# A change to a kernel

A Trainium2 kernel in Tile. Each change is traced through the code before it is run; then its result is given, and at the end why.

## The inputs

From the reference program:

~~~python
D_MODEL = 1024
BATCH = 1
SEQ = 256
DEPTH = 2
GRID_W = 64
CTX_LEN = 256
N_MOD = 9
D_FF = 2816
CONV_CH = D_MODEL
CONV_K = 31
DN_DK = 128
DN_DV = 128
DN_HEADS = D_MODEL // 128
DN_HK = DN_HEADS * DN_DK
DN_HV = DN_HEADS * DN_DV
SHORT_K = 3
CHUNK = 64
EPS = 1e-6
O_CONV = 0
O_QKV = O_CONV + 2 * CONV_CH
O_Z = O_QKV + 2 * DN_HK + DN_HV
O_AB = O_Z + DN_HV
O_GATE = O_AB + 4 * DN_HEADS
N_IN = O_GATE + 2 * D_MODEL
kernel_name = "hybrid_conformer_gdn_prefix_dit"
_drawn_inputs = setup_inputs
def setup_inputs(seed: int = 0) -> dict:
    key = jax.random.key(seed)
    ks = jax.random.split(key, 32)
    def nrm(k, shape, scale=1.0):
        return scale * jax.random.normal(k, shape, jnp.float32)
    dt = jnp.exp(jax.random.uniform(ks[20], (DEPTH, 2, DN_HEADS), jnp.float32, math.log(1e-3), math.log(1e-1)))
    return {
        "x": nrm(ks[0], (BATCH, SEQ, D_MODEL)),
        "c": nrm(ks[1], (BATCH, D_MODEL)),
        "ctx": nrm(ks[2], (BATCH, CTX_LEN, D_MODEL)),
        "c_ctx": nrm(ks[3], (D_MODEL,)),
        "ada_w": nrm(ks[4], (DEPTH, D_MODEL, N_MOD * D_MODEL), 0.5 * D_MODEL ** -0.5),
        "ada_b": nrm(ks[5], (DEPTH, N_MOD * D_MODEL), 0.02),
        "ffn1_norm": 1.0 + nrm(ks[6], (DEPTH, D_MODEL), 0.1),
        "ffn1_w13": nrm(ks[7], (DEPTH, D_MODEL, 2 * D_FF), D_MODEL ** -0.5),
        "ffn1_w2": nrm(ks[8], (DEPTH, D_FF, D_MODEL), D_FF ** -0.5),
        "mix_norm": 1.0 + nrm(ks[9], (DEPTH, D_MODEL), 0.1),
        "w_in": nrm(ks[10], (DEPTH, D_MODEL, N_IN), D_MODEL ** -0.5),
        "conv_dw": nrm(ks[11], (DEPTH, CONV_K, CONV_CH), CONV_K ** -0.5),
        "conv_dw_b": nrm(ks[12], (DEPTH, CONV_CH), 0.02),
        "conv_ln_g": 1.0 + nrm(ks[13], (DEPTH, CONV_CH), 0.1),
        "conv_ln_b": nrm(ks[14], (DEPTH, CONV_CH), 0.02),
        "conv_proj": nrm(ks[15], (DEPTH, CONV_CH, D_MODEL), CONV_CH ** -0.5),
        "dn_short": nrm(ks[16], (DEPTH, SHORT_K, 2 * DN_HK + DN_HV), SHORT_K ** -0.5),
        "dn_a_log": jnp.log(jax.random.uniform(ks[17], (DEPTH, 2, DN_HEADS), jnp.float32, 1.0, 16.0)),
        "dn_dt_bias": dt + jnp.log(-jnp.expm1(-dt)),
        "dn_onorm": 1.0 + nrm(ks[18], (DEPTH, DN_DV), 0.1),
        "dn_proj": nrm(ks[19], (DEPTH, DN_HV, D_MODEL), DN_HV ** -0.5),
        "w_out": nrm(ks[21], (DEPTH, D_MODEL, D_MODEL), D_MODEL ** -0.5),
        "ffn2_norm": 1.0 + nrm(ks[22], (DEPTH, D_MODEL), 0.1),
        "ffn2_w13": nrm(ks[23], (DEPTH, D_MODEL, 2 * D_FF), D_MODEL ** -0.5),
        "ffn2_w2": nrm(ks[24], (DEPTH, D_FF, D_MODEL), D_FF ** -0.5),
        "final_norm": 1.0 + nrm(ks[25], (D_MODEL,), 0.1),
    }
def setup_inputs(seed=0):
    import zlib
    import numpy as np
    out = dict(_drawn_inputs(seed))
    spreads = {}
    factors = {'ctx': 3.493,
     'c_ctx': 5.927,
     'conv_dw_b': 8.0,
     'conv_ln_g': 3.167,
     'conv_ln_b': 8.0,
     'dn_onorm': 3.675,
     'ffn2_norm': 2.708}
    for name, (base, spread) in spreads.items():
        noise = np.random.default_rng([zlib.crc32(name.encode()), seed]).standard_normal(out[name].shape)
        drawn = base * np.exp(spread * noise) if base else spread * noise
        out[name] = __import__('jax').numpy.asarray(drawn.astype(out[name].dtype))
    for name, factor in factors.items():
        out[name] = (out[name] * factor).astype(out[name].dtype)
    return out
~~~

## The kernel

This version passes the check below. Parts that the changes do not touch are left out, as marked.

~~~python
from contextlib import ExitStack
from itertools import chain
from types import SimpleNamespace
import numpy as np
import concourse.bacc as _bacc
import concourse.bass as bass
from concourse import bass_utils, mybir
from concourse.masks import make_identity, make_lower_triangular, make_upper_triangular
from concourse.tile import TileContext
F32 = mybir.dt.float32
F32R = mybir.dt.float32r
AF = mybir.ActivationFunctionType
ALU = mybir.AluOpType
PSUM = bass.MemoryType.PSUM
DRAM = bass.MemoryType.DRAM
D, KT, DFF, FT, H = 1024, 8, 2816, 22, 8
T = 512
EPS = 1e-6
FULL = slice(0, T)
STREAM = (slice(0, 256), slice(256, 512))
PLAN = ((0, 2, 3, 4, 4, 5, 6, 7, 9, 11, 15, 15, 16, 16), (13, 14, 15, 16, 17, 18, 24, 24, 24, 24, 24, 24, 24, 24))
MERGE = ((19, 1), (28, 2))
CP = (1000, 0)
def blk(b):
    return slice(32 * b, 32 * b + 32)
class Rows(list):
    def __getitem__(self, i):
        return list.__getitem__(self, i[1])[i[0], i[2]] if isinstance(i, tuple) else list.__getitem__(self, i)
class Net:
    def __init__(self, ctx, tc, a, out):
        self.tc, self.nc, self.a, self.out = tc, tc.nc, a, out
        nc = tc.nc
        pool = lambda name, bufs, **kw: ctx.enter_context(tc.tile_pool(name=name, bufs=bufs, **kw))
# ... lines 34 to 36 left out
        self.rawp = pool("rawp", 3)
# ... lines 38 to 45 left out
        cst = lambda name, n=128: self.cp.tile([128, n], F32, name=name)
        self.ident = cst("ident")
        make_identity(nc, self.ident)
        self.ones = cst("ones")
        nc.vector.memset(self.ones, 1.0)
        self.mhalf = cst("mhalf", 16)
        nc.vector.memset(self.mhalf, -0.5)
# ... lines 53 to 61 left out
    def left(self, name, bufs=1):
        return self.tc.tile_pool(name=name, bufs=bufs, side="left", reuse_waits="tile")
    def right(self, name, bufs=1):
        return self.tc.tile_pool(name=name, bufs=bufs, side="right", reuse_waits="tile")
    def psm(self):
        return self.pm.tile([128, 512], F32, tag="pm", name="pm")
    def psx(self):
        return self.px.tile([128, 512], F32, tag="px", name="px")
    def w512(self, name):
        return self.wk.tile([128, 512], F32, tag="w512", name=name, bufs=4)
    def background(self):
        self.credit += self.rate
        while self.bg and self.credit >= 1:
            self.credit -= 1
            self.bg.pop(0)()
    def beside(self, jobs, calls):
        self.bg, self.rate, self.credit = jobs, len(jobs) / calls, 0.0
    def split(self, hi, lo, x):
        nc = self.nc
        nc.scalar.activation(out=hi, in_=x, func=AF.Copy)
        nc.vector.tensor_tensor(out=lo, in0=x, in1=hi.bitcast(F32), op=ALU.subtract)
    def weights(self, src, nk, pool=None):
        nc = self.nc
        raw = self.rawp.tile([128, 8, 128], F32, tag="raw", name="raw")
        nc.sync.dma_start(out=raw[:, :nk, :], in_=src.rearrange("(k p) m -> p k m", p=128))
        kw = dict(bufs=4) if pool else {}
        hi, lo = ((pool or self.wp).tile([128, 8, 128], F32R, tag=t, name=t, **kw) for t in ("whi", "wlo"))
        with self.tc.high_priority():
            self.split(hi[:, :nk, :], lo[:, :nk, :], raw[:, :nk, :])
        self.background()
        return hi, lo
    def column(self, src, col):
        nk, k0, out = src.shape[0] // 128, 0, []
        for g in ([8] if nk == 8 else [8, 7, 7]):
            out.append((self.weights(src[k0 * 128:(k0 + g) * 128, col:col + 128], g), k0, g))
            k0 += g
        return out
    def mm3(self, ps, w, x, tok, n=None):
        nc = self.nc
        n = n or w[-1][1] + w[-1][2]
        for (wh, wl), k0, g in w:
            for j in range(g):
                k = k0 + j
                for p, (u, v) in enumerate(((wh, x[0]), (wh, x[1]), (wl, x[0]))):
                    nc.tensor.matmul(ps, lhsT=u[:, j, :], rhs=v[:, k, tok], start=k == 0 and p == 0, stop=k == n - 1 and p == 2)
    def project(self, src, col, x, tok):
        ps = self.psm()
        w = self.column(src, col)
        self.mm3(ps[:, tok], w, x, tok)
        return ps
    def project_halves(self, specs, x, after=None):
        ps = [self.psm() for _ in specs]
        ws = [self.column(src, col) for src, col in specs]
        for s, st in enumerate(STREAM):
            for p, w in zip(ps, ws):
                self.mm3(p[:, st], w, x, st)
            if after:
                after(s, ps)
        return ps
    def rows_to_cols(self, pieces, name, bufs=None):
        nc = self.nc
        tot = sum(p.shape[0] // 128 for p in pieces)
        rows = self.w512("rows")[:, :128]
        r = 0
        for p in pieces:
            m = p.shape[0] // 128
            self.small.dma_start(out=rows[r:r + m, :], in_=p.rearrange("(r c) -> r c", c=128))
            r += m
        ps = self.psx()
        nc.tensor.transpose(ps[:, :tot], rows[:tot, :], self.ident[:tot, :tot])
        cols = self.vp.tile([128, tot], F32, tag=name, name=name, **({} if bufs is None else dict(bufs=bufs))) if bufs != 0 else self.w512(name)[:, :tot]
        nc.vector.tensor_copy(out=cols, in_=ps[:, :tot])
        return cols
    def start(self, pool):
        nc, a = self.nc, self.a
        self.h = self.hp.tile([128, KT, T], F32, tag="h", name="h")
        xs, ss = [], self.sp.tile([128, 4], F32, tag="ss", name="ss", bufs=1)
        for t in range(4):
            src = (a["ctx"], a["x"])[t // 2][0]
            x = pool.tile([128, 1024], F32, tag="tok", name="xtok")
            nc.scalar.dma_start(out=x, in_=src[(t % 2) * 128:(t % 2) * 128 + 128, :])
            xs.append(x)
        self.decay, self.dtb = (self.cp.tile([128, 2, 2, 8], F32, name=n) for n in ("decay", "dtb"))
        flat = lambda t: t.rearrange("p l d h -> p (l d h)")
        for t, src in ((self.decay, "dn_a_log"), (self.dtb, "dn_dt_bias")):
            nc.sync.dma_start(out=flat(t), in_=a[src].rearrange("l d h -> (l d h)").partition_broadcast(128))
        nc.scalar.activation(out=flat(self.decay), in_=flat(self.decay), func=AF.Exp)
        nc.vector.tensor_scalar(out=flat(self.decay), in0=flat(self.decay), scalar1=-1.0, scalar2=None, op0=ALU.mult)
        g = self.rows_to_cols([a["c_ctx"], a["c"][0], a["final_norm"]], "gcols", 1)
        self.final = g[:, 16:24]
        self.sc = self.cp.tile([128, 8, 32], F32, name="sc")
        nc.vector.memset(self.sc, 0.0)
        nc.scalar.activation(out=self.sc[:, :, 0:2].rearrange("p k s -> p s k"),
                             in_=g[:, 0:16].rearrange("p (s k) -> p s k", s=2), func=AF.Silu)
        for t, x in enumerate(xs):
            junk = pool.tile([128, 1024], F32, tag="junk", name="junk", bufs=1)
            nc.scalar.activation(out=junk, in_=x, func=AF.Square, accum_out=ss[:, t:t + 1])
            for q in range(2):
                ps = self.psx()
                for j in range(4):
                    k = q * 4 + j
                    nc.tensor.transpose(ps[:, j * 128:(j + 1) * 128], x[:, k * 128:(k + 1) * 128], self.ident)
                nc.vector.tensor_copy(out=self.h[:, q * 4:q * 4 + 4, t * 128:(t + 1) * 128],
                                      in_=ps.rearrange("p (j t) -> p j t", j=4))
        return self.token_pow(ss, D)
    def layer(self, l):
        nc, a, vp = self.nc, self.a, self.vp
        y = SimpleNamespace(l=l)
        v = self.rows_to_cols([a[n][l] for n in ("ffn1_norm", "mix_norm", "ffn2_norm", "conv_dw_b", "conv_ln_g",
                                                 "conv_ln_b", "dn_onorm", "ada_b")], "v1")
        y.gn = [v[:, 0:8], v[:, 8:16], v[:, 16:24]]
        y.dwb, y.lng, y.lnb, y.onorm, y.adab = v[:, 24:32], v[:, 32:40], v[:, 40:48], v[:, 48:49], v[:, 49:121]
        y.mods = vp.tile([128, 9, 8, 2], F32, tag="mods", name="mods")
        y.nA = vp.tile([128, 3, 8, 2], F32, tag="nA", name="nA")
        y.gate = vp.tile([128, 3, 8, 2], F32, tag="gate", name="gate")
        return y
    def mixer_vectors(self, y):
        nc, a, vp = self.nc, self.a, self.vp
        y.dns = self.rows_to_cols([a["dn_short"][y.l].rearrange("t c -> (t c)")], "dns", 1)
        dw = a["conv_dw"][y.l]
        y.cdw = vp.tile([128, 31, 8], F32, tag="cdw", name="cdw", bufs=1)
        for t0, nt in ((0, 16), (16, 15)):
            c = self.rows_to_cols([dw[t0:t0 + nt].rearrange("t c -> (t c)")], "cdwp", 0)
            nc.vector.tensor_scalar(out=y.cdw[:, t0:t0 + nt, :].rearrange("p t k -> p (t k)"), in0=c, scalar1=0.5,
                                    scalar2=None, op0=ALU.mult)
    def modulation(self, y, mods, ps, k0, n, src):
        nc = self.nc
        sb = self.w512("adas")[:, :n]
        nc.scalar.activation(out=sb, in_=ps[:, :n], func=AF.Copy)
        pt = self.psx()
        for j in range(n // 128):
            nc.tensor.transpose(pt[:, j * 128:(j + 1) * 128], sb[:, j * 128:(j + 1) * 128], self.ident)
        v = src(pt[:, :n])
        g, nj = v.shape[1], v.shape[2]
        for i in range(g):
            m, r = (mods[0], i) if len(mods) == 1 else (mods[i], 0)
            ks = slice(k0 + r * nj, k0 + (r + 1) * nj)
            b = y.adab[:, m * 8 + ks.start:m * 8 + ks.stop]
            nc.vector.tensor_tensor(out=y.mods[:, m, ks], in0=v[:, i], in1=b.unsqueeze(2).to_broadcast([128, nj, 2]), op=ALU.add)
        for m in mods:
            q, r = divmod(m, 3)
            n = nj if len(mods) > 1 else g * nj
            ks = slice(k0, k0 + n)
            if r == 1:
                nc.vector.scalar_tensor_tensor(out=y.nA[:, q, ks], in0=y.mods[:, m, ks], scalar=1.0,
                                               in1=y.gn[q][:, ks].unsqueeze(2).to_broadcast([128, n, 2]), op0=ALU.add, op1=ALU.mult)
            if r == 2:
                nc.vector.tensor_scalar(out=y.gate[:, q, ks], in0=y.mods[:, m, ks], scalar1=0.5, scalar2=None, op0=ALU.mult)
    def ada_now(self, y, part, pool):
        nc = self.nc
        w = self.a["ada_w"][y.l]
        ps = self.psx()
        for k in (0, 4):
            for m in range(2):
                c0 = m * 1024 + part * 256
                wt = pool.tile([128, 4, 256], F32, tag="adaw", name="adaw", bufs=10)
                nc.sync.dma_start(out=wt, in_=w[k * 128:(k + 4) * 128, c0:c0 + 256].rearrange("(k p) c -> p k c", p=128))
                for i in range(4):
                    for j in range(2):
                        g = 2 * m + j
                        nc.tensor.matmul(ps[32 * g:32 * g + 32, :128], lhsT=self.sc[:, k + i, :], rhs=wt[:, i, j * 128:(j + 1) * 128],
                                         start=k + i == 0, stop=k + i == 7, tile_position=(0, 32 * g))
        return lambda: self.modulation(y, (0, 1), ps, 2 * part, 128, lambda pt: pt.rearrange("p (g j r) -> p g j r", g=2, j=2)[:, :, :, 0:2])
    def ada(self, y, mods):
        nc = self.nc
        w = self.a["ada_w"][y.l]
        def job(m, r, k, st):
            wt = self.rawp.tile([128, 2, 512], F32, tag="raw", name="adaw")
            c0 = m * 1024 + r * 512
            nc.sync.dma_start(out=wt, in_=w[k * 128:(k + 2) * 128, c0:c0 + 512].rearrange("(k p) c -> p k c", p=128))
            if k == 0:
                st.acc = self.bgp.tile([128, 2, 512], F32, tag="aacc", name="aacc")
            for j in range(2):
                for s in range(2):
                    c = self.sc[:, k + j, s:s + 1]
                    if k + j == 0:
                        nc.vector.tensor_scalar(out=st.acc[:, s], in0=wt[:, j], scalar1=c, scalar2=None, op0=ALU.mult)
                    else:
                        nc.vector.scalar_tensor_tensor(out=st.acc[:, s], in0=wt[:, j], scalar=c, in1=st.acc[:, s], op0=ALU.mult, op1=ALU.add)
            if k == 6:
                if r == 0:
                    st.ps = self.psx()
                for s in range(2):
                    g = 2 * s + r
                    nc.tensor.matmul(st.ps[32 * g:32 * g + 32, :], lhsT=self.ones[:, :32], rhs=st.acc[:, s],
                                     start=True, stop=True, tile_position=(0, 32 * g))
                if r == 1:
                    self.modulation(y, (m,), st.ps, 0, 512, lambda pt: pt.rearrange("p (j s g r) -> p g j s r", j=4, s=2, g=2)[:, :, :, :, 0])
        jobs = []
        for m in mods:
            st = SimpleNamespace()
            jobs += [lambda m=m, r=r, k=k, st=st: job(m, r, k, st) for r in range(2) for k in (0, 2, 4, 6)]
        return jobs
    def sums(self):
        self.all = self.wk.tile([128, 512], F32, tag="acc", name="acc", bufs=1)
        self.acc = [self.all[:, st] for st in STREAM]
    def sq_add(self, m, s):
        nc = self.nc
        if m == 0:
            nc.scalar.activation(out=self.acc[s], in_=self.h[:, 0, STREAM[s]], func=AF.Square)
            return
        t = self.wk.tile([128, 256], F32, tag="sq", name="sq", bufs=2)
        nc.scalar.activation(out=t, in_=self.h[:, m, STREAM[s]], func=AF.Square)
        nc.vector.tensor_tensor(out=self.acc[s], in0=self.acc[s], in1=t, op=ALU.add)
    def token_rstd(self, acc, count, ps=None):
        nc = self.nc
        nt = acc.shape[-1] // 128
        ps = ps or self.psx()
        for t in range(nt):
            nc.tensor.matmul(ps[:, t:t + 1], lhsT=acc[:, t * 128:(t + 1) * 128], rhs=self.ones[:, 0:1], start=True, stop=True)
        return self.token_pow(ps[:, :nt], count)
    def token_pow(self, ss, count):
        nc = self.nc
        nt = ss.shape[-1]
        ms = self.sp.tile([128, 4], F32, tag="ms", name="ms")
        nc.vector.tensor_scalar(out=ms[:, :nt], in0=ss, scalar1=1.0 / count, scalar2=EPS, op0=ALU.mult, op1=ALU.add)
        rs = self.sp.tile([128, 4], F32, tag="rs", name="rs")
        nc.gpsimd.tensor_tensor(out=rs[:, :nt], in0=ms[:, :nt], in1=self.mhalf[:, :nt], op=ALU.pow)
        return rs[:, :nt]
    def spread(self, rs):
        bc = self.psx()
        for t in range(rs.shape[-1]):
            self.nc.tensor.matmul(bc[:, t * 128:(t + 1) * 128], lhsT=rs[:, t:t + 1].to_broadcast([128, 128]), rhs=self.ident,
                                  start=True, stop=True)
        return bc
    def rstd(self, acc, count):
        return self.spread(self.token_rstd(acc, count))
    def open_norm(self):
        self.np_ctx = ExitStack()
        pool = self.np_ctx.enter_context(self.right("np"))
        self.n = (pool.tile([128, KT, T], F32R, name="nh"), pool.tile([128, KT, T], F32R, name="nl"))
    def norm(self, y, q, s, bc=None, ks=range(KT)):
        nc = self.nc
        nh, nl = self.n
        st = STREAM[s]
        bc = bc if bc is not None else self.rstd(self.acc[s], D)[:, :256]
        for k in ks:
            t1 = self.wk.tile([128, 256], F32, tag="t1", name="t1", bufs=3)
            nc.vector.scalar_tensor_tensor(out=t1, in0=self.h[:, k, st], scalar=y.nA[:, q, k, s:s + 1], in1=bc,
                                           op0=ALU.mult, op1=ALU.mult)
            B = y.mods[:, 3 * q, k, s:s + 1]
            nc.scalar.activation(out=nh[:, k, st], in_=t1, func=AF.Identity, bias=B)
            nc.vector.scalar_tensor_tensor(out=nl[:, k, st], in0=t1, scalar=B, in1=nh[:, k, st].bitcast(F32),
                                           op0=ALU.add, op1=ALU.subtract)
    def update_h(self, y, q, ps, m, s):
        st = STREAM[s]
        self.nc.vector.scalar_tensor_tensor(out=self.h[:, m, st], in0=ps[:, st], scalar=y.gate[:, q, m, s:s + 1],
                                            in1=self.h[:, m, st], op0=ALU.mult, op1=ALU.add)
        self.sq_add(m, s)
    def residual(self, y, q, w, x, streams, nxt, group):
        tok = FULL if len(streams) == 2 else STREAM[1]
        last = KT - group if len(streams) == 2 else KT
        self.sums()
        for m in range(last):
            ps = self.project(w, m * 128, x, tok)
            for s in streams:
                self.update_h(y, q, ps, m, s)
            if not nxt:
                self.out_tile(m)
        if nxt:
            self.open_norm()
        if last == KT:
            if nxt:
                self.norm(*nxt, 1)
            return
        def after(s, ps):
            for m in range(last, KT):
                self.update_h(y, q, ps[m - last], m, s)
            if nxt:
                self.norm(*nxt, s)
        self.project_halves([(w, m * 128) for m in range(last, KT)], x, after)
    def ffn(self, y, q, streams, nxt, jobs, ahead=()):
        nc = self.nc
        name = "ffn1" if q == 0 else "ffn2"
        w13, w2 = self.a[name + "_w13"][y.l], self.a[name + "_w2"][y.l]
        tok = FULL if len(streams) == 2 else STREAM[1]
        x, xctx = self.n, self.np_ctx
        self.beside(jobs, 64)
        with self.left("gp") as gp, self.left("bgp") as self.bgp:
            gh = gp.tile([128, FT, T], F32R, name="gh")
            gl = gp.tile([128, FT, T], F32R, name="gl")
            ahead = list(ahead)
            if len(streams) == 2 and not ahead:
                ahead = self.project_halves([(w13, 0), (w13, DFF), (w13, 128)], x)
            for f in range(FT):
                pa = ahead.pop(0) if ahead else self.project(w13, f * 128, x, tok)
                pb = ahead.pop(0) if ahead else self.project(w13, DFF + f * 128, x, tok)
                t = self.w512("silu")[:, tok]
                nc.scalar.activation(out=t, in_=pa[:, tok], func=AF.Silu)
                nc.vector.tensor_tensor(out=t, in0=t, in1=pb[:, tok], op=ALU.mult)
                self.split(gh[:, f, tok], gl[:, f, tok], t)
            xctx.close()
            self.residual(y, q, w2, (gh, gl), streams, nxt, 1)
    def short_conv(self, y, ps, m, tok, outs):
        nc = self.nc
        w = [y.dns[:, j * 24 + m:j * 24 + m + 1] for j in range(3)]
        t = self.w512("sconv")
        d3 = t[:, tok].rearrange("p (s t) -> p s t", t=256)
        x = ps[:, tok].rearrange("p (s t) -> p s t", t=256)
        nc.scalar.activation(out=t[:, tok], in_=ps[:, tok], func=AF.Copy, scale=w[1])
        nc.vector.scalar_tensor_tensor(out=d3[:, :, 1:], in0=x[:, :, :255], scalar=w[0], in1=d3[:, :, 1:], op0=ALU.mult, op1=ALU.add)
        nc.vector.scalar_tensor_tensor(out=d3[:, :, :255], in0=x[:, :, 1:], scalar=w[2], in1=d3[:, :, :255], op0=ALU.mult, op1=ALU.add)
        for out, o in outs or [(t[:, tok], tok)]:
            nc.scalar.activation(out=out, in_=t[:, o], func=AF.Silu)
        return t
    def cols(self, name):
        return self.sp.tile([128, 2, 4, 8], F32, tag="tk_" + name, name=name, bufs=1)
    def decays(self, y, ps):
        nc, sp = self.nc, self.sp
        flat = lambda x: x.rearrange("p d t h -> p (d t h)")
        ab = self.w512("ab")
        nc.vector.tensor_copy(out=ab[:32, :], in_=ps[:32, :])
        pt = self.psx()
        for t in range(4):
            nc.tensor.transpose(pt[:, t * 32:(t + 1) * 32], ab[:32, t * 128:(t + 1) * 128], self.ident[:32, :32])
        pv = pt[:, :128].rearrange("p (t x d h) -> p x d t h", t=4, x=2, d=2)
        x, g, e = self.cols("x"), self.cols("g"), self.cols("e")
        y.beta = self.cols("beta")
        nc.vector.tensor_tensor(out=x, in0=pv[:, 0], in1=self.dtb[:, y.l].unsqueeze(2).to_broadcast([128, 2, 4, 8]), op=ALU.add)
        for d in range(2):
            nc.scalar.activation(out=y.beta[:, d], in_=pv[:, 1, d], func=AF.Tanh, scale=0.5)
        nc.vector.tensor_scalar(out=flat(y.beta), in0=flat(y.beta), scalar1=0.5, scalar2=0.5, op0=ALU.mult, op1=ALU.add)
        nc.vector.scalar_tensor_tensor(out=flat(e), in0=flat(x), scalar=-1.0, in1=flat(x), op0=ALU.mult, op1=ALU.min)
        nc.scalar.activation(out=flat(e), in_=flat(e), func=AF.Exp)
        nc.scalar.activation(out=flat(e), in_=flat(e), func=AF.Ln, bias=self.ones[:, 0:1])
        nc.vector.scalar_tensor_tensor(out=flat(x), in0=flat(x), scalar=0.0, in1=flat(e), op0=ALU.max, op1=ALU.add)
        nc.vector.tensor_tensor(out=g, in0=x, in1=self.decay[:, y.l].unsqueeze(2).to_broadcast([128, 2, 4, 8]), op=ALU.mult)
        yield
        pg = self.psx()
        for d in range(2):
            nc.tensor.matmul(pg[:, d * 32:(d + 1) * 32], lhsT=self.tri[d], rhs=flat(g)[:, d * 32:(d + 1) * 32], start=True, stop=True)
        nc.tensor.matmul(pg[:, 64:128], lhsT=self.ones, rhs=flat(g), start=True, stop=True)
        y.gc = gc = x
        gl, y.egc, y.egl, y.kd = e, self.cols("egc"), self.cols("egl"), self.cols("kd")
        nc.vector.tensor_copy(out=flat(gc), in_=pg[:, :64])
        nc.vector.tensor_copy(out=flat(gl), in_=pg[:, 64:128])
        nc.scalar.activation(out=flat(y.egc), in_=flat(gc), func=AF.Exp)
        nc.scalar.activation(out=flat(y.egl), in_=flat(gl), func=AF.Exp)
        nc.vector.tensor_tensor(out=flat(gl), in0=flat(gl), in1=flat(gc), op=ALU.subtract)
        nc.scalar.activation(out=flat(y.kd), in_=flat(gl), func=AF.Exp)
        yield
        y.rows = []
        for j, v in enumerate((gc, y.egc)):
            ps = self.psx()
            nc.tensor.transpose(ps[:64, :128], flat(v), self.ident)
            sb = self.w512("gr")[:64, :128]
            nc.vector.tensor_copy(out=sb, in_=ps[:64, :128])
            dr = self.dp.tile([64, 128], F32, name=f"grow{y.l}{j}")
            nc.sync.dma_start(out=dr, in_=sb)
            y.rows.append(dr)
    def decay_matrices(self, y, R):
        nc = self.nc
# ... lines 414 to 426 left out
    def inverse_norms(self, y, ss):
# ... lines 428 to 432 left out
        else:
            nc.vector.tensor_copy(out=sb[:64, :256], in_=ss[:64, :256])
            nc.vector.tensor_copy(out=sb[:, 256:], in_=ss[:, 256:])
        pt = self.psx()
        r, u = self.cols("r"), self.cols("g")
        y.rk, y.rq = r[:, 0], r[:, 1]
        for t in range(4):
            np_ = 128 if both or t >= 2 else 64
            nc.tensor.transpose(pt[:, t * 128:t * 128 + np_], sb[:np_, t * 128:(t + 1) * 128], self.ident[:np_, :np_])
        pv = pt.rearrange("p (t x q r) -> p x t q r", t=4, x=2, q=2)
        if not both:
            nc.vector.memset(u[:, 1, 0:2], 1.0)
        for x_, (s1, s2) in enumerate(((1.0, EPS), (128.0, 128.0 * EPS))):
            t0 = 0 if both or x_ == 0 else 2
            for q in range(2):
                nc.vector.tensor_scalar(out=u[:, x_, t0:, q * 4:q * 4 + 4], in0=pv[:, x_, t0:, q, 0:4],
                                        scalar1=s1, scalar2=s2, op0=ALU.mult, op1=ALU.add)
        flat = lambda x: x.rearrange("p d t h -> p (d t h)")
        w = self.cols("e")
        r, u, w = flat(r), flat(u), flat(w)
# ... lines 453 to 458 left out
        y.nb, y.ns = self.cols("nb"), self.cols("ns")
        two = lambda x: x.rearrange("p d t h -> p d (t h)")
        nc.vector.tensor_tensor(out=y.beta, in0=y.beta, in1=rkb, op=ALU.mult)
        nc.vector.scalar_tensor_tensor(out=two(y.nb), in0=two(y.beta), scalar=-1.0, in1=two(rkb), op0=ALU.mult, op1=ALU.mult)
        nc.vector.tensor_tensor(out=y.ns, in0=y.nb, in1=y.egc, op=ALU.mult)
    def gram(self, y, R, K, Q, pool, psp):
        nc = self.nc
        for t in range(4):
# ... lines 467 to 469 left out
            if need_q:
                pt = pool.tile([128, 2, 8, 128], F32, tag="m8", name="pt")
            for h2 in range(4):
                ps = self.psx()
                for j in range(2):
                    h = h2 * 2 + j
# ... lines 476 to 480 left out
                for x in ((1, 0) if need_q else (0,)):
                    src = ps[:, x * 256:x * 256 + 256].rearrange("p (h i) -> p h i", h=2).unsqueeze(1).to_broadcast([128, 2, 2, 128])
                    nc.vector.tensor_tensor(out=pt[:, :, hs, :] if x else e, in0=src, in1=e, op=ALU.mult)
            if need_q:
                nc.sync.dma_start(out=psp[t], in_=pt.rearrange("p d h i -> p (d h i)"))
    def solve(self, y, R, pool):
        nc = self.nc
        dv = nc.vector
        m8 = lambda name: pool.tile([128, 2, 32, 32], F32, tag="m8", name=name)
        nbu = self.sp.tile([128, 2, 32], F32, tag="nbu", name="nbu", bufs=1)
        dv.transpose(out=nbu.rearrange("p d i -> p (d i)"), in_=y.nb.rearrange("p d t h -> p (d t h)"))
        G = m8("G")
# ... lines 493 to 497 left out
        M = m8("M")
# ... lines 499 to 502 left out
        X = m8("X")
        nc.gpsimd.memset(X, 0.0)
        dv.memset(X.rearrange("p d a b -> p d (a b)")[:, :, 0:1024:33], 1.0)
        for k in range(31):
            r, c = 31 - k, k + 1
            tmp = [pool.tile([128, 256], F32, tag=f"tmp{d}", name="tmp", bufs=1)[:, :r * c].rearrange("p (r c) -> p r c", r=r)
# ... lines 509 to 514 left out
        XT = m8("XT")
# ... lines 516 to 518 left out
    def merge_blocks(self, y, R, X, XT, pool, xpool, beside):
        nc = self.nc
        dv = nc.vector
        XN = xpool.tile([128, 32, 64], F32, name="XN")
        XB = xpool.tile([128, 2, 32, 32], F32, name="XB")
# ... lines 524 to 531 left out
        Y = pool.tile([128, 32, 64], F32, tag="m8", name="Y")
        nbf = y.nb.rearrange("p d t h -> p (d t h)")
        bm = self.sp.tile([128, 2, 32], F32, tag="bm", name="bm", bufs=1)
        for d in range(2):
# ... lines 536 to 539 left out
            nc.gpsimd.tensor_copy(out=bm[hs, 1], in_=nbf[hs, d * 32:(d + 1) * 32])
        at = lambda d, u: (R[u // 16], d, (u % 16) // 8, u % 8)
        def Rb(d, u, p, c):
            r, d, t, h = at(d, u)
            return r[p, d, t, h, c]
        pairs = ((0, 0, 1), (0, 2, 3), (1, 1, 0), (1, 3, 2))
        for g in range(2):
            py = self.psx()
            for v in range(16):
                u = g * 16 + v
# ... lines 550 to 555 left out
        for g in range(2):
            px, pn = self.psx(), self.psx()
            for v in range(16):
                u = g * 16 + v
# ... lines 560 to 580 left out
        for g in range(4):
            py = self.psx()
            for v in range(8):
                u = g * 8 + v
                for d in range(2):
                    F, S = half[d], half[1 - d]
# ... lines 587 to 592 left out
        for g in range(4):
            px = self.psx()
            for v in range(8):
                u = g * 8 + v
                for d in range(2):
                    F, S = half[d], half[1 - d]
# ... lines 599 to 601 left out
            for d in range(2):
                F, S = half[d], half[1 - d]
                nc.scalar.activation(out=R[g // 2][F, d, g % 2, :, S], in_=px[F, :].rearrange("p (v j) -> p v j", j=64), func=AF.Copy)
    def scan(self, y, S, R, K, qsp, V, o, psp, pool, beside):
        nc = self.nc
        tile = lambda name, bufs: pool.tile([128, 4, 128], F32, tag=name, name=name, bufs=bufs)
        four = lambda p: p.rearrange("p (h k) -> p h k", h=4)
        jobs = []
        for st in range(2):
            for step in range(2):
                for q, d in ((0, 0), (0, 1), (1, 0), (1, 1)):
                    tt = step if d == 0 else 1 - step
                    jobs.append(SimpleNamespace(st=st, q=q, d=d, tt=tt, t=2 * st + tt, step=step, tok=slice(tt * 128, (tt + 1) * 128),
                                                hs=slice(q * 4, q * 4 + 4), first=st == 0 and step == 0, last=st == 1 and step == 1,
                                                need_o=y.l == 0 or st == 1))
        def prepare(g):
            g.bv = tile("bv", 4)
            nc.vector.tensor_tensor(out=g.bv, in0=four(V[:, g.t, g.q * 512:g.q * 512 + 512]),
                                    in1=y.beta[:, g.d, g.t, g.hs].unsqueeze(2).to_broadcast([128, 4, 128]), op=ALU.mult)
        def load(g):
            if not g.last:
                g.kd = tile("kd", 2)
                pk = self.psx()
                for j in range(4):
                    nc.tensor.transpose(pk[:, j * 128:(j + 1) * 128], K[g.st][:, g.q * 4 + j, g.tok], self.ident)
# ... lines 627 to 629 left out
            if g.need_o:
                g.pt = tile("pt", 2)
                nc.sync.dma_start(out=g.pt.rearrange("p h i -> p (h i)"), in_=psp[g.t][:, g.d * 1024 + g.q * 512:g.d * 1024 + g.q * 512 + 512])
                if not g.first:
                    g.qt, q = tile("qt", 2), tile("q", 1)
# ... lines 635 to 639 left out
        def residue(g):
            if g.first:
                return
            p = self.psm()
            for j in range(4):
                h = g.q * 4 + j
                nc.tensor.matmul(p[:, j * 128:(j + 1) * 128], lhsT=K[g.st][:, h, g.tok], rhs=S[g.d][:, h, :], start=True, stop=True)
            for j in range(4):
                h = g.q * 4 + j
                nc.vector.scalar_tensor_tensor(out=g.bv[:, j, :], in0=p[:, j * 128:(j + 1) * 128], scalar=y.ns[:, g.d, g.t, h:h + 1],
                                               in1=g.bv[:, j, :], op0=ALU.mult, op1=ALU.add)
        def values(g):
            p = self.psm()
            for j in range(4):
                nc.tensor.matmul(p[:, j * 128:(j + 1) * 128], lhsT=R[g.st][:, g.d, g.tt, g.q * 4 + j, :], rhs=g.bv[:, j, :], start=True, stop=True)
            g.vn = g.bv
            nc.scalar.activation(out=g.vn, in_=four(p), func=AF.Copy)
        def update(g):
            if not g.last:
                p = self.psx()
                for j in range(4):
                    nc.tensor.matmul(p[:, j * 128:(j + 1) * 128], lhsT=g.kd[:, j, :], rhs=g.vn[:, j, :], start=True, stop=True)
            if g.need_o:
                po = self.psx()
                for j in range(4):
                    c = po[:, j * 128:(j + 1) * 128]
                    if not g.first:
                        nc.tensor.matmul(c, lhsT=g.qt[:, j, :], rhs=S[g.d][:, g.q * 4 + j, :], start=True, stop=False)
                    nc.tensor.matmul(c, lhsT=g.pt[:, j, :], rhs=g.vn[:, j, :], start=g.first, stop=True)
                if g.step == 0:
                    nc.scalar.activation(out=o[:, g.t, g.hs, :], in_=four(po), func=AF.Copy)
# ... lines 671 to 686 left out
    def conv(self, y, glu, ysp, ysum, pool, tok):
        nc = self.nc
        ctx = tok.start == 0
        for k in range(KT):
            x = pool.tile([128, 8, 94], F32, tag="cx", name="cx")
# ... lines 692 to 703 left out
            o = pool.tile([128, 512], F32, tag="cy", name="cy")
# ... lines 705 to 716 left out
    def conv_norm(self, y, ysp, ysum, tok, tile, yh, yl):
        nc = self.nc
        pm = self.psx()
        nc.tensor.matmul(pm[:, tok], lhsT=self.ones, rhs=ysum[:, tok], start=True, stop=True)
        mean = tile("h", 6, "mean", F32)[:, tok]
        nc.vector.tensor_scalar(out=mean, in0=pm[:, tok], scalar1=1.0 / D, scalar2=None, op0=ALU.mult)
        acc, ts = ysum[:, tok], []
        for k in range(KT):
            if k % 4 == 0:
                yield
            t = tile("l", k, "yc", F32)[:, tok]
            ts.append(t)
            nc.sync.dma_start(out=t, in_=ysp[k][:, tok])
            nc.vector.tensor_tensor(out=t, in0=t, in1=mean, op=ALU.subtract)
            if k == 0:
                nc.scalar.activation(out=acc, in_=t, func=AF.Square)
            else:
                q = self.w512("ysq")[:, tok]
                nc.scalar.activation(out=q, in_=t, func=AF.Square)
                nc.vector.tensor_tensor(out=acc, in0=acc, in1=q, op=ALU.add)
        yield
        bc = self.rstd(acc, D)
        r = tile("h", 7, "yr", F32)[:, tok]
        nc.scalar.activation(out=r, in_=bc[:, :tok.stop - tok.start], func=AF.Copy)
        for k in range(KT):
# ... lines 742 to 745 left out
            nc.scalar.activation(out=t, in_=t, func=AF.Silu, bias=y.lnb[:, k:k + 1])
            yh.append(tile("h", k, "yh", F32R))
            yl.append(tile("l", k, "yl", F32R))
            self.split(yh[k][:, tok], yl[k][:, tok], t)
        yield
    def out_norm(self, y, o, s, zsp, oh, ol):
        nc = self.nc
        st, ts = STREAM[s], slice(2 * s, 2 * s + 2)
        so = self.sp.tile([128, 2, 8], F32, tag="so", name="so")
        for q in range(2):
            hs = slice(4 * q, 4 * q + 4)
            for tt in range(2):
                for h in range(4 * q, 4 * q + 4):
                    sq = self.wk.tile([128, 256], F32, tag="sq", name="osq", bufs=2)[:, :128]
# ... lines 760 to 767 left out
            for h in range(4 * q, 4 * q + 4):
                z = self.wk.tile([128, 256], F32, tag="t1", name="z", bufs=3)
                nc.sync.dma_start(out=z, in_=zsp[h][:, st])
                ps = self.psx()
                for tt in range(2):
                    nc.tensor.transpose(ps[:, tt * 128:(tt + 1) * 128], o[:, 2 * s + tt, h, :], self.ident)
                nc.vector.scalar_tensor_tensor(out=z, in0=ps[:, :256], scalar=y.onorm, in1=z, op0=ALU.mult, op1=ALU.mult)
                self.split(oh[:, h, st], ol[:, h, st], z)
    def mixer(self, y, nxt):
# ... lines 777 to 780 left out
        dram = lambda name, cols: self.dp.tile([128, cols], F32, name=f"{name}_{l}")
# ... lines 782 to 786 left out
        stacks = {n: ExitStack() for n in ("conv", "k", "m8", "q", "xn", "o", "post", "scan", "oh", "m")}
        opn = lambda n, side, bufs=1: stacks[n].enter_context(side(n, bufs))
        kp = opn("k", self.left)
        R = [kp.tile([128, 2, 2, 8, 128], F32, name=f"R{s}") for s in range(2)]
        K = [kp.tile([128, 8, 256], F32, name=f"K{s}") for s in range(2)]
        m8 = opn("m8", self.left, 2)
        qp = opn("q", self.left)
        Q = [qp.tile([128, 8, 256], F32, name=f"Q{s}") for s in range(2)]
# ... lines 795 to 805 left out
        nc.sync.dma_start(out=hsp, in_=self.h.rearrange("p k t -> p (k t)"))
        ss = self.psx()
        def sums(r, sq4, sqs):
            for g, tk in enumerate(sqs):
                nc.tensor.matmul(ss[32 * g:32 * g + 32, tk], lhsT=self.sel[:, 31 - r:63 - r], rhs=sq4[:, g, tk],
                                 start=r == 0, stop=r == 3, tile_position=(0, 32 * g))
        wait = []
        for r in range(4):
            sq4 = m8.tile([128, 4, 512], F32, tag="m8", name="sq4")
            sqs = []
            for kq, h in ((0, r), (0, r + 4), (1, r), (1, r + 4)):
# ... lines 817 to 821 left out
                for v, st in outs:
                    nc.scalar.activation(out=sq4[:, len(sqs), st], in_=v, func=AF.Square)
                sqs.append(tk)
                if len(sqs) == 2 and wait:
                    sums(*wait.pop())
            wait.append((r, sq4, sqs))
        def gate(dst, col, fn, sc, k):
            ps = self.project(w_in, col + k * 128, x, tok)
            t_ = self.w512("gz")
            nc.scalar.activation(out=t_[:, tok], in_=ps[:, tok], func=fn, scale=sc)
            nc.scalar.dma_start(out=dst[k][:, tok], in_=t_[:, tok])
        def value(h):
            ps = self.project(w_in, 4096 + h * 128, x, FULL)
            late.append((h, self.short_conv(y, ps, 16 + h, FULL, None)))
            if len(late) > 2:
                v_tokens(*late.pop(0))
        def v_tokens(h, vt):
            pt = self.psx()
            for t in range(4):
                nc.tensor.transpose(pt[:, t * 128:(t + 1) * 128], vt[:, t * 128:(t + 1) * 128], self.ident)
            if h == 0:
                V.append(self.hp.tile([128, 4, 1024], F32, tag="h", name="V"))
            nc.scalar.activation(out=V[0][:, :, h * 128:(h + 1) * 128], in_=pt.rearrange("p (t c) -> p t c", t=4), func=AF.Copy)
        V, late = [], []
        todo = [lambda args=(dst, col, fn, sc, k): gate(*args)
                for dst, col, fn, sc in ((zsp, 5120, AF.Silu, 1.0), (asp, 6176, AF.Tanh, 0.5), (bsp, 7200, AF.Tanh, 0.5))
                for k in range(KT)] + [lambda h=h: value(h) for h in range(H)]
        def some(n):
            for _ in range(min(n, len(todo))):
                todo.pop(0)()
# ... lines 852 to 858 left out
        X, XT = self.solve(y, R, m8)
        before, every = MERGE[l]
        some(before - 2)
        points = iter(range(12))
        self.merge_blocks(y, R, X, XT, m8, opn("xn", self.left), lambda: some(next(points) % every == 0))
        some(len(todo))
        for args in late:
            v_tokens(*args)
        ysum = self.wk.tile([128, 512], F32, tag="acc", name="ysum", bufs=1)
        with self.tc.high_priority(offset=CP[l]):
# ... lines 869 to 873 left out
        o = opn("o", self.right).tile([128, 4, 8, 128], F32, name="o")
        post = opn("post", self.right)
        ytile = lambda part, k, name, dt: post.tile([128, T], dt, tag=f"{part}{k}", name=name)
        yh, yl = Rows(), Rows()
        spool = opn("scan", self.right)
        S = [spool.tile([128, 8, 128], F32, name=f"S{d}") for d in range(2)]
        def load(src, name):
            t_ = self.w512(name)
            nc.sync.dma_start(out=t_[:, tok], in_=src[:, tok])
            return t_[:, tok]
        oh, ol, mh, ml = [None] * 4
        def branch(m, gate, w, parts, last):
            g, other = load(gate[m], "g"), load(msp[m], "other") if last else None
            ps = self.project(w[l], m * 128, parts, tok)
            nc.vector.scalar_tensor_tensor(out=g, in0=g, scalar=1.0, in1=ps[:, tok], op0=ALU.add, op1=ALU.mult)
            if last:
                nc.vector.tensor_tensor(out=g, in0=g, in1=other, op=ALU.add)
                self.split(mh[:, m, tok], ml[:, m, tok], g)
            else:
                nc.sync.dma_start(out=msp[m][:, tok], in_=g)
        norm = self.conv_norm(y, ysp, ysum, tok, ytile, yh, yl)
        step = lambda: next(norm)
        conv = [lambda m=m: branch(m, asp, a["conv_proj"], (yh, yl), l == 1) for m in range(KT)]
        dn = [lambda m=m: branch(m, bsp, a["dn_proj"], (oh, ol), l == 0) for m in range(KT)]
        beside = {}
        for i, f in zip(PLAN[l], [step] * 6 + conv):
            beside.setdefault(i, []).append(f)
        self.scan(y, S, R, K, qsp, V[0], o, psp, spool, beside)
        stacks["scan"].close()
        stacks["k"].close()
        self.h = self.hp.tile([128, KT, T], F32, tag="h", name="h")
        nc.sync.dma_start(out=self.h.rearrange("p k t -> p (k t)"), in_=hsp)
        op, mpool = opn("oh", self.left), opn("m", self.left)
        oh, ol = (op.tile([128, KT, T], F32R, name=nm) for nm in ("oh", "ol"))
        mh, ml = (mpool.tile([128, KT, T], F32R, name=nm) for nm in ("mh", "ml"))
# ... lines 909 to 918 left out
    def out_tile(self, m):
        nc = self.nc
        if m == 0:
            self.last = [[self.psx() for _ in range(2)] for _ in range(2)]
        o = self.wk.tile([128, 256], F32, tag="t1", name="fin", bufs=3)
        nc.vector.tensor_scalar(out=o, in0=self.h[:, m, STREAM[1]], scalar1=self.final[:, m:m + 1], scalar2=None, op0=ALU.mult)
        for t in range(2):
            nc.tensor.transpose(self.last[t][m // 4][:, m % 4 * 128:m % 4 * 128 + 128], o[:, t * 128:(t + 1) * 128], self.ident)
    def finish(self):
        nc = self.nc
        rs = self.token_rstd(self.acc[1], D, self.psm())
        for t in range(2):
            for g in range(2):
                y = self.w512("fin")
                if g:
                    nc.vector.tensor_scalar(out=y, in0=self.last[t][g], scalar1=rs[:, t:t + 1], scalar2=None, op0=ALU.mult)
                else:
                    nc.scalar.activation(out=y, in_=self.last[t][g], func=AF.Copy, scale=rs[:, t:t + 1])
                (nc.sync, nc.scalar)[g].dma_start(out=self.out[0, t * 128:(t + 1) * 128, g * 512:(g + 1) * 512], in_=y)
def build(ctx, tc, a, out):
    net = Net(ctx, tc, a, out)
    with net.left("start", 4) as pool:
# ... lines 941 to 950 left out
        def product(i, part):
            ks = slice(2 * part, 2 * part + 2)
            net.mm3(first[i], [([w[:, ks] for w in ws[i]], 2 * part, 2)], net.n, FULL, 8)
        for part in range(4):
            c = (0, DFF, 128, DFF + 128)[part]
            ws.append(net.weights(w13[:, c:c + 128], 8, pool))
            for k in (2 * part, 2 * part + 1):
                for s in range(2):
# ... lines 959 to 967 left out
    def vectors(y, jobs):
        return jobs[:12] + [lambda: net.mixer_vectors(y)] + jobs[12:]
    net.ffn(y[0], 0, (0, 1), (y[0], 1), vectors(y[0], net.ada(y[0], range(2, 9))), first)
    net.mixer(y[0], (y[0], 2))
# ... lines 972 to 977 left out
ORDER = ("x", "c", "ctx", "c_ctx", "ada_w", "ada_b", "ffn1_norm", "ffn1_w13", "ffn1_w2", "mix_norm", "w_in", "conv_dw",
         "conv_dw_b", "conv_ln_g", "conv_ln_b", "conv_proj", "dn_short", "dn_a_log", "dn_dt_bias", "dn_onorm", "dn_proj",
         "w_out", "ffn2_norm", "ffn2_w13", "ffn2_w2", "final_norm")
def kernel(**inputs):
    arrays = {n: np.ascontiguousarray(np.asarray(inputs[n])) for n in ORDER}
    nc = _bacc.Bacc("TRN2", target_bir_lowering=False, num_devices=1)
    aps = {n: nc.dram_tensor(n + "_in", v.shape, mybir.dt.from_np(v.dtype), kind="ExternalInput").ap()
           for n, v in arrays.items()}
    out = nc.dram_tensor("out_0_dram", arrays["x"].shape, F32, kind="ExternalOutput").ap()
    with TileContext(nc) as tc:
        with ExitStack() as ctx:
            build(ctx, tc, aps, out)
    r = bass_utils.run_bass_kernel_spmd(nc, [{n + "_in": v for n, v in arrays.items()}], core_ids=[0])
    return r.results[0]["out_0_dram"]
~~~

## The check

Each version is built for the chip and then run in the instruction-level simulator with its race detector on. The run must end, and the outputs must be finite and agree with the reference within bounds. A version can fail by a data race, a semaphore race, a deadlock, NaN or inf, wrong values, a read of memory that it has not written, or a refusal by the build. The simulator fills memory that was never written with NaN and refuses most reads of bytes that still belong to an earlier tile. Tile gives a tile its slot at its first write; tiles of one tag take their slots in the order in which the code first writes them, while other ready work may be reordered; a deadlock over slots is found when the kernel is built.

## Change 1, to the kernel above

~~~diff
--- before.py
+++ after.py
@@ -230,7 +230,8 @@
             c0 = m * 1024 + r * 512
             nc.sync.dma_start(out=wt, in_=w[k * 128:(k + 2) * 128, c0:c0 + 512].rearrange("(k p) c -> p k c", p=128))
             if k == 0:
-                st.acc = self.bgp.tile([128, 2, 512], F32, tag="aacc", name="aacc")
+                st.acc = self.bgp.tile([128, 2, 512], F32, tag="aacc", name="aacc", bufs=2)
+                st.accs.append(st.acc)
             for j in range(2):
                 for s in range(2):
                     c = self.sc[:, k + j, s:s + 1]
@@ -238,18 +239,15 @@
                         nc.vector.tensor_scalar(out=st.acc[:, s], in0=wt[:, j], scalar1=c, scalar2=None, op0=ALU.mult)
                     else:
                         nc.vector.scalar_tensor_tensor(out=st.acc[:, s], in0=wt[:, j], scalar=c, in1=st.acc[:, s], op0=ALU.mult, op1=ALU.add)
-            if k == 6:
-                if r == 0:
-                    st.ps = self.psx()
-                for s in range(2):
-                    g = 2 * s + r
-                    nc.tensor.matmul(st.ps[32 * g:32 * g + 32, :], lhsT=self.ones[:, :32], rhs=st.acc[:, s],
+            if k == 6 and r == 1:
+                ps = self.psx()
+                for g in range(4):
+                    nc.tensor.matmul(ps[32 * g:32 * g + 32, :], lhsT=self.ones[:, :32], rhs=st.accs[g % 2][:, g // 2],
                                      start=True, stop=True, tile_position=(0, 32 * g))
-                if r == 1:
-                    self.modulation(y, (m,), st.ps, 0, 512, lambda pt: pt.rearrange("p (j s g r) -> p g j s r", j=4, s=2, g=2)[:, :, :, :, 0])
+                self.modulation(y, (m,), ps, 0, 512, lambda pt: pt.rearrange("p (j s g r) -> p g j s r", j=4, s=2, g=2)[:, :, :, :, 0])
         jobs = []
         for m in mods:
-            st = SimpleNamespace()
+            st = SimpleNamespace(accs=[])
             jobs += [lambda m=m, r=r, k=k, st=st: job(m, r, k, st) for r in range(2) for k in (0, 2, 4, 6)]
         return jobs
     def sums(self):
~~~

### Trace

1. The diff, in order.
 - Hunk 1: the tile under tag `aacc` ([128, 2, 512] F32, 4096 bytes a partition, pool `bgp`) goes from the pool's one slot to `bufs=2`. Each new tile is appended to `st.accs`.
 - Hunk 2: the PSUM tile moves from job r=0, k=6 (kept in `st.ps` until r=1) to job r=1, k=6 as a local `ps`. The four column-tile matmuls are now issued together and read `st.accs[g % 2][:, g // 2]`. `modulation` takes `ps`.
 - Also in hunk 2: `SimpleNamespace(accs=[])`, one per `m`.

2. Indices. Is each quadrant still fed the same data? The old code has `g = 2 * s + r` with `rhs=st.acc[:, s]` of the current r. So r = g % 2 and s = g // 2.
 - g=0: accs[0][:, 0], that is r=0, s=0.
 - g=1: accs[1][:, 0], that is r=1, s=0.
 - g=2: accs[0][:, 1].
 - g=3: accs[1][:, 1].
 
 All four match the old pairs. The rearrangement `"p (j s g r) -> p g j s r", j=4, s=2, g=2` is unchanged, with 32 columns per quadrant after each transpose and column 0 taken.

3. List contents. Could `accs` have the wrong length or order at the read? The jobs of one `m` are `for r in range(2) for k in (0, 2, 4, 6)`: (0,0), (0,2), (0,4), (0,6), (1,0), (1,2), (1,4), (1,6). `background` uses `self.bg.pop(0)()`, so the order holds. Job (0,0) appends accs[0], job (1,0) appends accs[1], and job (1,6) reads both. `vectors` inserts one job at position 12, between (1,2) and (1,4) of the second m; it touches neither `accs` nor `aacc`. Each m has its own namespace through `st=st`, so a shared list is ruled out.

4. Completeness of each accumulator. At k=0, j=0, `tensor_scalar` writes `st.acc[:, s]` for s=0 and 1, covering all 2 x 512 columns. The other seven k-tiles add into it. Job (1,0) rebinds `st.acc` to the second tile, so later r=1 adds leave accs[0] alone. Every byte the matmuls read was written under that tile object.

5. Slots. Does the longer life of accs[0] starve the tag? First m: slot A for r=0, slot B for r=1, both last read by the four matmuls of (1,6). Next m: the first write at (0,0) needs a free slot and depends on those matmuls, which come earlier in the code. The matmuls need accs[1] finished (earlier VectorE work), `ones`, and a `px` bank. No matmul of m depends on a write of m+1, so no cycle arises. The last m, 8, repeats this. One slot would have been a cycle; with `bufs=2` exactly two tiles are live.

6. PSUM. The old `st.ps` held a `px` slot across four or more jobs; the new one is taken and consumed inside one job. In `modulation`, `sb` is copied from `ps`, then `pt = self.psx()` takes a second bank, as earlier. Between job (0,6) and (1,6) one bank fewer is held, so pressure falls. Release of `ps` needs only the ScalarE copy, which precedes the transposes.

7. Bits and banks. Four `start=True` matmuls write partitions 32g to 32g+31 of one bank, 512 fp32 columns, exactly 2 KiB. The Trainium skill says that on trn2 a first matmul clears the bits over the bank on the quadrants it writes, so these four do not touch each other's quadrant. Concurrent access to a bank from different column tiles on disjoint partitions is allowed; the row tile is 0 for all four, so the forbidden row-tile case is absent. `ps[:, :512]` is then fully written before the copy. The read by ScalarE follows through the tile dependency.

8. Operands. `self.ones[:, :32]` is [128, 32] F32 and `accs[..][:, s]` is [128, 512] F32, both in SBUF from partition 0. These are the operand forms used earlier, so legality is unchanged. `ps` as a local does not clash with another name in `job`.

9. Does a job run after its pool closes? `bgp` lives through one `ffn`. First call: `jobs` has 7 x 8 + 1 = 57, rate 57/64, exact in binary. The printed `FT` loop, with `ahead` supplying four, gives 40 calls of `weights`, and w2 gives 8 x 3 = 24, so 64 in all. Credit reaches 57 at the last call, and every job runs inside. The later `ffn` calls (lines 972 to 977) are left out. Only a split of one m's eight jobs between two calls would matter, and no printed line makes one.

10. Space. Growth is 4096 bytes. In `ffn`: gh and gl are 2 x 22 x 512 x 4 = 90112, `bgp` becomes 8192, `np` is 32768, so 131072. Compare the scan phase: K and R 49152, o 16384, post 16 x 2048 = 32768, scan S 8192 plus 11 x 2048 = 22528, so 129024 before any unseen tile. The old `ffn` sum was 126976, and the `start` pool had 4 x 8192 + 16384 + 40960 + 4096 = 94208 beside the norm tiles. The new sum passes the visible mixer sum by 2048.
 Other pools: h 16384 (if one slot), `wk` about 15360, `raw` 12288. `wp` with three slots, one for each column of such a `project_halves`, takes 24576. Small constants are near 12000. That estimate is about 211700 against about 212800 usable. The depths of `wp`, `hp` and `vp` stand in left-out lines, so the exact total cannot be formed; this remains the open risk.

11. Weighing. Indexing, slot turnover and bank use all close on printed lines. The riskiest new access is the read of `st.accs[0]` at (1,6) after `st.acc` was rebound, and `bufs=2` on `aacc` closes it. The main possible failure left is a refusal for lack of space, which no printed sum establishes. The forecast is a pass.

Verdict before the run: it passes the check (chance of passing: 83 in 100).

### Result

The version passed the check. It also gave the right result on a Trainium2 chip.

## Why change 1 passed

A near version deadlocked:

~~~text
DeadlockException: Deadlock detected!
Tile aacc_822 (needed by I-823, InstTensorScalarPtr from kernel.py::239) is waiting for a slot of tag 'aacc' (without tag= or offset=, a tile's tag is its name) of pool 'bgp' (bufs=1); all of that tag's slots are held by aacc_663.
Tile raw_936 (needed by I-937, InstDMACopy from kernel.py::86) is waiting for a slot of tag 'raw' (without tag= or offset=, a tile's tag is its name) of pool 'rawp' (bufs=3); all of that tag's slots are held by adaw_820, adaw_863, adaw_900.
If the tiles on a line above must be live at the same time, raise bufs= for their tag or give some of them another tag.
  line 985, in kernel: with TileContext(nc) as tc:
~~~

From that version to this one:

~~~diff
--- before.py
+++ after.py
@@ -231,5 +231,5 @@
             nc.sync.dma_start(out=wt, in_=w[k * 128:(k + 2) * 128, c0:c0 + 512].rearrange("(k p) c -> p k c", p=128))
             if k == 0:
-                st.acc = self.bgp.tile([128, 2, 512], F32, tag="aacc", name="aacc")
+                st.acc = self.bgp.tile([128, 2, 512], F32, tag="aacc", name="aacc", bufs=2)
                 st.accs.append(st.acc)
             for j in range(2):
~~~

The place most easily broken is the life of `accs[0]`. The base kernel read it with two matmuls in job (r=0, k=6), so a single `aacc` slot was free before r=1 began. After the change both accumulators are read together under `if k == 6 and r == 1:`, so the first must survive while the second is built. `bufs=2` on `aacc` provides exactly the two slots needed; the next `m` writes only after those matmuls, which come earlier in the code.

The near version differs only in that argument. Its message has `aacc_822`, first written by `I-823`, a `tensor_scalar`, waiting for the one slot held by `aacc_663`. The last readers of `aacc_663` are the matmuls of (1,6), issued among ones that read `aacc_822`. The `adaw` tiles whose readers fill `aacc_822` then stay unread: `adaw_820`, `adaw_863` and `adaw_900`, likely (1,0), (1,2) and (1,4), hold all three `raw` slots, and `raw_936`, a weight load, waits behind them.

The deciding rule comes from the message: tiles of a tag that must be live at the same time need that many slots. The quadrant indices also hold: `st.accs[g % 2][:, g // 2]` restates the old `g = 2 * s + r`.

The trace in hindsight. Step 5 decided it: two tiles live, two slots, and one slot a cycle, which the near version's run confirms.

Step 3 is false in "between (1,2) and (1,4) of the second m". `jobs[:12]` holds the eight jobs of the first m and four of the second, so the inserted job sits between (0,6) and (1,0). Its finding stands, since that job touches neither `accs` nor `aacc`.

Step 10 rested on left-out pool depths and a guess of about 12000 bytes for constants; the build settles that the space suffices. Step 9 left the later `ffn` calls open and took the four `ahead` tiles from lines partly left out; the pass settles both.

To carry over. When a change postpones the reads of a tile past the first write of the next tile of the same tag, count how many must be live at once and compare that with the tag's `bufs`.
